# A change to a kernel

A Trainium2 kernel in raw Bass. Each change is traced through the code before it is run; then its result is given, and at the end why.

## The inputs

From the reference program:

~~~python
D_MODEL = 1024
BATCH = 1
SEQ = 512
DEPTH = 1
D_MIX = D_MODEL
DIFF_WIDTH = D_MIX // 2
DIFF_HEADS = 4
DIFF_QK_DIM = 64
DIFF_V_DIM = DIFF_WIDTH // DIFF_HEADS
NSA_WIDTH = D_MIX - DIFF_WIDTH
NSA_HEADS = 8
NSA_HEAD_DIM = NSA_WIDTH // NSA_HEADS
NSA_KV_HEADS = 2
NSA_GROUP = NSA_HEADS // NSA_KV_HEADS
CMP_BLOCK = 32
CMP_STRIDE = 16
CMP_HIDDEN = 256
SEL_BLOCK = 64
SEL_TOPK = 8
N_LOCAL_BLOCKS = 2
FORCE_BONUS = 1000.0
WINDOW = 512
Q_BLOCK = 128
SEL_Q_BLOCK = 32
RMS_EPS = 1e-6
NEG_BIG = -1e30
COL_DIFF_Q = DIFF_HEADS * 2 * DIFF_QK_DIM
COL_DIFF_K = DIFF_HEADS * 2 * DIFF_QK_DIM
COL_DIFF_V = DIFF_WIDTH
COL_DIFF_Z = DIFF_WIDTH
COL_NSA_Q = NSA_WIDTH
COL_NSA_KV = 6 * NSA_KV_HEADS * NSA_HEAD_DIM
COL_NSA_Z = NSA_WIDTH
COL_NSA_GATE = 3 * NSA_HEADS
IN_COLS = COL_DIFF_Q + COL_DIFF_K + COL_DIFF_V + COL_DIFF_Z + COL_NSA_Q + COL_NSA_KV + COL_NSA_Z + COL_NSA_GATE
D_CONV = 512
CONV_K = 3
N_HEADS = 8
HEAD_DIM = 64
D_ATTN = N_HEADS * HEAD_DIM
N_IDX_HEADS = 8
def setup_inputs(seed=0):
    out = dict(first_inputs(seed))
    for name, value in second_inputs(seed + 1).items():
        if name != "x":
            out[name + "_2"] = value
    return out
def setup_inputs(seed=0):
    import zlib
    import numpy as np
    out = dict(_drawn_inputs(seed))
    spreads = {}
    factors = {'norm_g': 2.673,
     'diff_q_norm_g': 4.71,
     'diff_k_norm_g': 5.756,
     'diff_lambda_q1': 34.09,
     'diff_lambda_k2': 3.112,
     'diff_subln_g': 4.824,
     'nsa_q_norm_g': 8.0,
     'nsa_k_norm_g': 8.0,
     'cmp_pos': 3.667,
     'cmp_b1': 8.0,
     'g_mix_2': 2.696,
     'b_gate_2': 8.0,
     'g_ffn_2': 11.792,
     'g_final_2': 7.745,
     'rel_bias_2': 3.434}
    for name, (base, spread) in spreads.items():
        noise = np.random.default_rng([zlib.crc32(name.encode()), seed]).standard_normal(out[name].shape)
        drawn = base * np.exp(spread * noise) if base else spread * noise
        out[name] = __import__('jax').numpy.asarray(drawn.astype(out[name].dtype))
    for name, factor in factors.items():
        out[name] = (out[name] * factor).astype(out[name].dtype)
    return out
~~~

## The kernel

This version passes the check below. Parts that the changes do not touch are left out, as marked.

~~~python
import math
from collections import Counter
from contextlib import ExitStack
import concourse.bass as bass
import numpy as np
from concourse import mybir
P = 128
T = 512
D = 1024
NT = T // P
ND = D // P
DH = 64
# ... lines 13 to 38 left out
R_NORM, R_MIX, R_FFN, R_BGATE, R_CONV, R_B1, R_POS = 0, 8, 16, 24, 40, 52, 56
R_GDQ, R_GDK, R_GNQ, R_GKC, R_GKS, R_GKW, R_GSUB = 88, 89, 90, 91, 92, 93, 94
NROWS = 95
# ... lines 42 to 65 left out
        self.c0, self.m, self.kind, self.idx = c0, m, kind, idx
class Unit:
    def __init__(self, name, parts, nk, width, tiles, k0=0, first=True, last=True, act=False, token=False):
        self.name, self.parts, self.nk, self.width, self.tiles = name, parts, nk, width, tiles
# ... lines 70 to 79 left out
def build(nc, a, out):
# ... lines 81 to 85 left out
    def feature_unit(name, w, c0, kind, j):
        return Unit(name, [(rows_of(w, 0, ND, c0 + 256 * j, 256), 0, 256)], ND, 256,
                    [Tile(0, P, kind, 2 * j), Tile(P, P, kind, 2 * j + 1)])
    def token_units(name, w, c0, kind, half, ktiles=ND, act=False):
# ... lines 90 to 93 left out
        tiles = [Tile(0, P, kind, (half, i)) for i in range(NT)]
        return [Unit(name, [(rows_of(w, s, end - s, c0, 512), 0, 512)], end - s, 512, tiles, k0=s, first=s == 0,
                     last=end == ktiles, act=act, token=True)
                for s, end in zip(starts, starts[1:] + [ktiles])]
    def two_parts(name, c0, c1, kind):
        return Unit(name, [(rows_of(w1in, 0, ND, C_KV + c0, 128), 0, 128),
                           (rows_of(w1in, 0, ND, C_KV + c1, 128), 128, 128)], ND, 256,
# ... lines 101 to 104 left out
    kv_u = Unit("cmp_kv", [(rows_of(w1in, 0, ND, C_KV, 256), 0, 256)], ND, 256,
                [Tile(0, P, "cmp", 0), Tile(P, P, "cmp", 1)])
    nk_u, nv_u = two_parts("nsa_k", 256, 512, "kd"), two_parts("nsa_v", 384, 640, "vd")
    nv_u.tiles, nv_u.token = [Tile(0, P, "vd", i) for i in range(NT)], True
    dv_u = [Unit("diff_v", [(rows_of(w1in, 0, ND, C_DV, 256), 0, 256)], ND, 256,
# ... lines 110 to 116 left out
    kik_u = Unit("k_ik_v_iw", [(rows_of(w2in, 0, ND, C_K, 64), 0, 64), (rows_of(w2in, 0, ND, C_IK, 64), 64, 64),
                               (rows_of(w2in, 0, ND, C_V, 64), 128, 64), (rows_of(w2in, 0, ND, C_IW, 8), 192, 8)], ND, 200,
# ... lines 119 to 124 left out
    out2_u = (token_units("out_2", a["w_out_2"][0], 0, "residual", 0)
              + token_units("out_2", a["w_out_2"][0], 512, "residual", 1))
    FFN_STEPS = DFF // 256
    FFN_PIECES = ND * 256 // PIECE
    PLAIN_STEPS = 2
    FAST_STEPS = FFN_STEPS - PLAIN_STEPS
    ffn_u = [Unit("ffn", None, ND, 256, None) for _ in range(2 * PLAIN_STEPS)]
# ... lines 132 to 162 left out
    order = (dq_u[:1] + [kv_u] + dk_u[:1] + dq_u[1:] + dk_u[1:] + nq_u + [nk_u] + dv_u + [nv_u] + nz_u + z_u
             + out1_u + iq_u + [kik_u] + q_u + cb_u + cc_u + cx_u + gate_u + branch_u + out2_u + ffn_u + down_u)
# ... lines 165 to 167 left out
    for n, u in enumerate(order):
# ... lines 169 to 174 left out
        u.hi_n = ND * 256 // PIECE if u in hi_in_pieces else 1
# ... lines 176 to 243 left out
    def follow(u):
        group = [t for t in u.tiles if t.kind in NORM + AUX_COPY]
# ... lines 246 to 260 left out
    def split_ahead(u, nxt, size):
# ... lines 262 to 267 left out
        for n, o in enumerate(range(0, ND * 256, PIECE)):
# ... lines 269 to 274 left out
    def project(us, banks, size, before=None):
        for u in us:
            started = False
            for j, t in enumerate(u.tiles):
                if u.first:
                    t.bank, t.waits = take(banks)
                for k in range(0, u.nk, size):
# ... lines 282 to 289 left out
                    unit_end = end and j == len(u.tiles) - 1
                    half_read = t is gate_u[-1].tiles[-1] and not end
# ... lines 292 to 300 left out
                    if end and u.last:
                        evacuated(t)
                        if t.kind == "branch_b" and t.idx < 4:
                            split_source("merged", t.idx)
                    tick()
            if u.last:
                follow(u)
                fresh[0] = None
    fresh, last_gate_half, turned_last = [None], [None], [None]
    norms_so_far = [0]
    h_hi_at, h_lo_at = {}, {}
    def split_high(what, m):
        h_hi_at[what, m] = ("h_hi_done", upto("h_hi_done"))
        emit("split_high", what=what, m=m)
    def split_low(what, m):
        h_lo_at[what, m] = ("h_lo_done", upto("h_lo_done"))
        emit("split_low", what=what, m=m, hi=h_hi_at[what, m][1])
    def split_source(what, m):
        split_high(what, m)
        split_low(what, m)
    def transposed_norm(gain, banks):
        ts = []
        for k in range(ND):
            t = Tile(0, P, "transpose", k)
            t.bank = banks[k % (ND - 1)]
            t.waits = left[t.bank]
            t.done = upto("tile_done")
            t.hi = upto("h_hi_done")
            h_hi_at[gain, k] = ("h_hi_done", t.hi)
            h_lo_at[gain, k] = ("h_lo_done", upto("h_lo_done"))
            left[t.bank] = [h_lo_at[gain, k]]
            ts.append(t)
        emit("transpose_norm", gain=gain, nth=norms_so_far[0], tiles=ts)
# ... lines 334 to 339 stand in the diff
                dsa=[Job("dsa", parts) for g in range(0, DSA_HEADS // 2, 2) for parts in steps_of(g)])
    for g in range(0, NSA_HEADS // 2, 2):
        jobs["nsa"] += [Job("nsa", ((g + n, NT - 1),), compressed=True) for n in range(2)]
        jobs["nsa"] += [Job("nsa", parts, br) for br in range(2) for parts in steps_of(g)]
    for js in jobs.values():
        scored = [j for j in js if not j.compressed]
        for g in {g for j in scored for g, _ in j.parts}:
            of_g = [j for j in scored if any(g == g_ for g_, _ in j.parts)]
            of_g[0].new.append(g)
            of_g[-1].done.append(g)
    sub_n = t_n = job_n = pair_n = 0
    t_end = []
    for which in ("diff", "nsa", "dsa"):
        for j in jobs[which]:
            j.n, j.r, j.t, j.pair = job_n, sub_n, t_n, pair_n
            j.nt = 1 if which == "diff" else 2
            job_n += 1
            sub_n += 0 if j.compressed else 2
            t_n += j.nt
            pair_n += which != "diff" and not j.compressed
            t_end += [job_n] * j.nt
    pt_at, pt_count = [], Counter()
    for which in ("diff", "nsa", "dsa"):
        for j in jobs[which]:
            for c in range(j.nt):
                name = "pt_dve" if j in jobs["nsa"][-3:] and c == 1 else "pt_done"
                pt_count[name] += 1
                pt_at.append((name, pt_count[name]))
    nsa_last = jobs["nsa"][-4:]
    alternate = {nsa_last[1].t + c: nsa_last[0].t + c for c in range(2)}
    alternate.update({nsa_last[3].t + c: nsa_last[1].t + c for c in range(2)})
    turned_before = {nsa_last[n].t + c: nsa_last[n - 2].t + c for n in (2, 3) for c in range(2)}
    sub_job = [j for which in ("diff", "nsa", "dsa") for j in jobs[which] for _ in range(0 if j.compressed else 2)]
# ... lines 373 to 401 left out
    RING4, RING2 = (0, 1, 2, 3), (0, 1)
# ... lines 403 to 405 left out
        t.bank, t.waits = 6, left[6] + left[7]
# ... lines 407 to 415 left out
    project(dq_u[:1] + [kv_u] + dk_u[:1], RING4, 4, small_arrays)
# ... lines 417 to 425 left out
    project(dq_u[1:] + dk_u[1:], RING4, 4)
# ... lines 427 to 438 left out
    project(nq_u, RING4, 4)
    later(3, lambda: scores(0))
    later(7, lambda: scores(1))
    project([nk_u], RING4, 4)
    turn[RING4] = 2
    project(dv_u, RING4, 8)
    turn[RING4] = 0
# ... lines 446 to 478 left out
        t.bank, t.waits = take(RING2)
        t.done = upto("tile_done")
        t.ve = upto("mix_done")
# ... lines 482 to 511 left out
    def banks_after(last, ring):
        b = ring[turn[ring] % len(ring)]
        return [x for x in (4, 5, 6, 7, 0, 1, 2, 3) if x not in (b, last)] + [last]
    transposed_norm(R_MIX, banks_after(out1_u[-1].tiles[-1].bank, RING4))
    AUXB[0] = (4, 5)
    project(iq_u + [kik_u], RING4, 4)
    project(q_u[:1], RING4, 4)
# ... lines 519 to 524 left out
            if at_index[0] < 3 * DSA_HEADS // 2:
                emit("index", m=at_index[0])
                at_index[0] += 1
        if at_index[0] == 3 * DSA_HEADS // 2:
            at_index[0] += 1
            emit("select")
    project(q_u[1:] + cb_u, RING4, 4, index)
    project(cc_u + cx_u, RING4, 4)
    pieces = [0]
    def among_gates():
        n = pieces[0]
        pieces[0] += 1
        if n < 4:
            emit("convolve", m=n)
        if n in (12, 14, 16) or n >= 18:
            attend("dsa")
        if n == 31:
            for m in range(4):
                split_source("branches", m)
    project(gate_u[:2], RING4, 4, among_gates)
    project(gate_u[2:], RING2, 4, among_gates)
    attend("dsa", steps_left["dsa"])
    left[3] = left[6] = pt_at[t_n - 2:t_n]
    left[2] = left[7] = [("o_out", (NSA_HEADS + DSA_HEADS) // 2)]
    left[4] = left[5] = [("lg_done", sub_n)]
    last_gate, last_gate_evac = count["tile_done"], count["sc_evac"]
    for m in range(4, 8):
        split_source("branches", m)
    fresh[0] = "branches"
    project(branch_u[:2], RING4, 4)
    fresh[0] = "branches"
    project(branch_u[2:], RING4, 4)
    for m in range(4, ND):
        split_source("merged", m)
# ... lines 559 to 565 stand in the diff
    emit("ffn", **ffn_at)
    count["tile_done"] += 4 * PLAIN_STEPS
    fresh[0] = None
    left[0], left[1] = [("gsilu", 2 * PLAIN_STEPS - 1)], [("gsilu", 2 * PLAIN_STEPS)]
    left[2], left[3] = [("act_done", 2 * PLAIN_STEPS - 1)], [("act_done", 2 * PLAIN_STEPS)]
    for j, u in enumerate(ffn_u):
        u.used = ("tile_done", ffn_at["tile"] + 2 * j + 2)
    turn[RING4] = 0
    project(down_u, RING4, 4)
    flush()
    units_before_ffn = order[:ffn_u[0].n]
    merged_tiles = out2_u[0].tiles + out2_u[-1].tiles
    ctx = ExitStack()
    with ctx:
        def sb(name, shape, dt=F32):
            return ctx.enter_context(nc.sbuf_tensor(name, shape, dt))
        def sem(name):
            return ctx.enter_context(nc.semaphore(name))
        const = sb("const", [P, K_END])
        col = sb("col", [P, NROWS])
        relb = sb("relb", [BUCKETS, DSA_HEADS])
        lam_in = sb("lam_in", [P, 4, DH])
        cmp_w2 = sb("cmp_w2", [P, 2, 2, DH])
        raw = sb("raw", [P, 2, 2048])
        w_hi = sb("w_hi", [P, 2, 2048], F32R)
        w_lo = sb("w_lo", [P, 2, 2048], F32R)
        h_hi = sb("h_hi", [P, ND, T], F32R)
        h_lo = sb("h_lo", [P, ND, T], F32R)
        xres = sb("xres", [P, NT, D])
        with nc.sbuf_tensor("pool", [P, 16384], F32) as pool, nc.sbuf_tensor("zs", [P, NT, D], F32) as zs:
            pass
        below_sums = sb("below_sums", [P, 12288])
        token_sums = sb("token_sums", [P, 8, 1024], F32R)
# ... lines 599 to 653 left out
        split_sources = dict(mix=[mix(k) for k in range(ND)],
                             branches=[ya[:, m, :] for m in range(4)] + [ot2[:, m, :] for m in range(4)],
                             merged=[gate(m) for m in range(ND)])
# ... lines 657 to 666 left out
        bank = [ctx.enter_context(nc.psum_tensor(f"bank{j}", [P, T], F32)) for j in range(8)]
# ... lines 668 to 691 left out
        def turned_free(t):
            if t in turned_before:
                return t_end[turned_before[t]]
            return 0 if t in alternate or t < PRING else t_end[t - PRING]
        const_in, w0_in = sem("const_in"), sem("w0_in")
        first_in, small_in, w1_in = sem("first_in"), sem("small_in"), [sem(f"w1_in{j}") for j in range(4)]
        x_in = [sem(f"x_in{i}") for i in range(NT)]
        raw_in = [sem("raw_in0"), sem("raw_in1")]
        hi_done, lo_done, part_done, tile_done = sem("hi_done"), sem("lo_done"), sem("part_done"), sem("tile_done")
        lo_dve = sem("lo_dve")
        sc_evac, ve_evac, res_done, branch_done = sem("sc_evac"), sem("ve_evac"), sem("res_done"), sem("branch_done")
        col_tr, col_done, setup_done, eps_done = sem("col_tr"), sem("col_done"), sem("setup_done"), sem("eps_done")
        lam_dot, lam_exp, zero_done = sem("lam_dot"), sem("lam_exp"), sem("zero_done")
        second_square = sem("second_square")
        squares, base_done, roots, xn_done = sem("squares"), sem("base_done"), sem("roots"), sem("xn_done")
        h_hi_done, h_lo_done = sem("h_hi_done"), sem("h_lo_done")
        square_hi, square_lo, ones_done = sem("square_hi"), sem("square_lo"), sem("ones_done")
        aux_in, aux_done, aux_root, aux_copied = sem("aux_in"), sem("aux_done"), sem("aux_root"), sem("aux_copied")
        recip_done, norm_done, kd_done = sem("recip_done"), sem("norm_done"), sem("kd_done")
        dve_step = sem("dve_step")
        s_done, lg_done, ex_done, p_done = sem("s_done"), sem("lg_done"), sem("ex_done"), sem("p_done")
        scale_done, tr_done, pt_done, pv_done = sem("scale_done"), sem("tr_done"), sem("pt_done"), sem("pv_done")
        pt_dve = sem("pt_dve")
        diff_evac, o_out, mix_done = sem("diff_evac"), sem("o_out"), sem("mix_done")
        flat_done, hid_mm, hid_done, kc_mm = sem("flat_done"), sem("hid_mm"), sem("hid_done"), sem("kc_mm")
        hid_copied, hid_turned = sem("hid_copied"), sem("hid_turned")
        kc_squares, kc_avg, kc_root, kc_done = sem("kc_squares"), sem("kc_avg"), sem("kc_root"), sem("kc_done")
        cmp_s_done, cmp_lg_done, cmp_ex_done, cmp_p_done = sem("cmp_s_done"), sem("cmp_lg_done"), sem("cmp_ex_done"), sem("cmp_p_done")
        diff_sums, diff_root, diff_recip, diff_out = sem("diff_sums"), sem("diff_root"), sem("diff_recip"), sem("diff_out")
        table_in, rows_mm = sem("table_in"), sem("rows_mm")
        rows_done, scratch_in, bias_in = sem("rows_done"), sem("scratch_in"), sem("bias_in")
        ix_s, ix_relu, ix_acc, topk_done = sem("ix_s"), sem("ix_relu"), sem("ix_acc"), sem("topk_done")
        conv_done = sem("conv_done")
# ... lines 725 to 731 stand in the diff
        gain_done, recip_last, y_act = sem("gain_done"), sem("recip_last"), sem("y_act")
        gfin_in, y_done, out_done = sem("gfin_in"), sem("y_done"), sem("out_done")
        bias_dram = nc.dram_tensor("bias_dram", [DSA_HEADS, BIASW], F32, kind="Internal").ap()
        by_name = dict(hi_done=hi_done, lo_done=lo_done, lo_dve=lo_dve, aux_in=aux_in, ve_evac=ve_evac, sc_evac=sc_evac, hid_done=hid_done, res_done=res_done,
                       branch_done=branch_done, aux_root=aux_root, aux_done=aux_done, aux_copied=aux_copied,
                       norm_done=norm_done, cmp_lg_done=cmp_lg_done, h_lo_done=h_lo_done,
                       h_hi_done=h_hi_done, col_done=col_done,
                       rows_done=rows_done, mix_done=mix_done, gsilu=gsilu, act_done=act_done, part_done=part_done,
                       tile_done=tile_done, diff_evac=diff_evac, pt_done=pt_done, pt_dve=pt_dve, lg_done=lg_done, o_out=o_out, ix_relu=ix_relu, kc_done=kc_done,
                       kc_squares=kc_squares)
        def wait_free(engine, waits):
            for name, value in waits:
                engine.wait_ge(by_name[name], value)
        def slot(t, n, u):
            return t[:, n % 2, 0:u.nk * u.width].rearrange("p (k c) -> p k c", c=u.width)
        def act_pieces(u):
            o = 4 * (u.act0 % 2)
            return [(o + k, u.k0 + k, 1) for k in range(u.nk)] if u.act0 == 0 else [(o, u.k0, u.nk)]
        def act_done_at(u, j):
            return j + 1 if u.act0 == 0 else down_u[0].nk + u.act0
        def squares_at(nth, half, i):
            return max(i, 1) if nth == 0 else NT - 1 + 2 * NT * (nth - 1) + NT * half + i + 1
        def normed_at(nth, i):
            return (NT + 2) * nth + i + 1
        gains = dict(dq=lambda idx: st[:, ST_GDQ + idx:ST_GDQ + idx + 1], dk=lambda idx: col[:, R_GDK:R_GDK + 1],
                     nq=lambda idx: st[:, ST_GNQ + idx:ST_GNQ + idx + 1], kd=lambda idx: col[:, R_GKS + idx:R_GKS + idx + 1])
        dests = dict(dq=dq, dk=dk, nq=nq, kd=kda)
        def operands(job, c, g, i):
            rows = slice(DH * c, DH * c + DH)
            toks = slice(P * i, P * i + P)
            n = P * (i + 1)
            if job.which == "diff":
                return dq[rows, g, toks], dk[rows, g, 0:n]
# ... lines 765 to 782 left out
        h_f32, t3_f32 = region(4096, ND, T), region(8192, 4, 256)
        b11, b12 = h_f32[:, 0:4, 0:256], h_f32[:, 0:4, 256:T]
        b21, b22 = h_f32[:, 4:8, 0:256], h_f32[:, 4:8, 256:T]
# ... lines 786 to 790 left out
        def _(sp):
# ... lines 792 to 801 left out
            def small_loads():
                rows = [(R_MIX, a["g_mix_2"][0].rearrange("(r c) -> r c", c=P)),
                        (R_FFN, a["g_ffn_2"][0].rearrange("(r c) -> r c", c=P)),
# ... lines 805 to 877 left out
        def _(pool_e):
# ... lines 879 to 897 left out
            for kind, e in plan:
                if kind == "split" and e["u"].lo_by == "lo_done":
                    split_lo(e["u"])
                    if e["u"] is dv_u[-1]:
                        finish(nk_u.tiles[1])
# ... lines 903 to 906 left out
                if kind == "finish" and e["t"] is not nk_u.tiles[1]:
# ... lines 908 to 915 left out
                if kind == "ffn":
                    n0 = e["n"]
                    def ffn_lo(n, value):
                        pool_e.wait_ge(hi_done, value)
                        for o in range(0, ND * 256, PIECE):
# ... lines 921 to 953 left out
        def _(sc):
            act_fn = nc.scalar.activation
            def split_first(o):
                sc.wait_ge(raw_in[0] if o >= ND * 128 else w0_in, 16)
                act_fn(w_hi[:, 0, o:o + PIECE], raw[:, 0, o:o + PIECE], ACT.Copy).then_inc(hi_done, 1)
            def split_hi(u, cols):
# ... lines 960 to 962 left out
                act_fn(w_hi[:, u.n % 2, cols], raw[:, u.n % 2, cols], ACT.Copy).then_inc(hi_done, 1)
            def split_act_hi(u):
# ... lines 965 to 968 left out
                for o, k, nk in act_pieces(u):
                    act_fn(h_hi[:, o:o + nk, :], act[:, k:k + nk, :], ACT.Copy).then_inc(a_hi_done, 1)
            def evacuate(t):
# ... lines 972 to 975 left out
                if kind == "hidden":
                    sc.wait_ge(hid_turned, t.done)
                    for j in range(2):
                        act_fn(hid[:, idx, j, :], bank[6 + j][:, 0:2 * NCMP], ACT.Silu,
                               bias=col[:, R_B1 + 2 * idx + j:R_B1 + 2 * idx + j + 1]).then_inc(hid_done, 1)
                    return
                sc.wait_ge(tile_done, t.done)
                if kind in NORM + AUX_COPY:
# ... lines 984 to 986 left out
                    act_fn(scratch(t), src, ACT.Square if kind in NORM else ACT.Copy).then_inc(aux_in, 1)
                    if kind in NORM:
                        if t.nth == 1:
                            sc.wait_ge(rows_done, 2)
                            sc.wait_ge(const_in, 16)
                            act_fn(ones_r[:, :], ones, ACT.Copy).then_inc(ones_done, 1)
# ... lines 993 to 995 left out
                        act_fn(squares_r[:, 2 * (idx % 2), :], scratch(t), ACT.Copy).then_inc(square_hi, 1)
                if kind in ("z", "nz"):
# ... lines 998 to 1000 left out
                    act_fn(mix(idx + (4 if kind == "nz" else 0)), src, ACT.Tanh, scale=0.5).then_inc(sc_evac, 1)
                if kind == "vd":
                    act_fn(vd[:, :, idx, :], src[:, 0:256].rearrange("p (b c) -> p b c", b=2), ACT.Copy).then_inc(sc_evac, 1)
                if kind == "dv":
                    act_fn(dv[:, idx[1], 0:256], src[:, 0:256], ACT.Copy).then_inc(sc_evac, 1)
                if kind == "dv_ng":
                    act_fn(dv[:, idx[1], 256:T], src[:, 0:256], ACT.Copy)
                    act_fn(ngt[:, idx[1], :], src[:, 256:280], ACT.Tanh, scale=0.5).then_inc(sc_evac, 1)
                if kind == "iq":
                    act_fn(iq[:, idx, :], src, ACT.Copy).then_inc(sc_evac, 1)
                if kind == "q2":
                    act_fn(q2[:, idx, :], src, ACT.Copy, scale=-(DH ** -0.5)).then_inc(sc_evac, 1)
                if kind in ("cb", "cc", "cx"):
                    dst = dict(cb=ya, cc=cc, cx=cx)[kind][:, idx, :]
                    act_fn(dst, src, ACT.Copy).then_inc(sc_evac, 1)
                if kind == "gate":
# ... lines 1017 to 1020 left out
                    act_fn(gate(idx), src, ACT.Tanh, scale=0.5, bias=col[:, R_BGATE + idx:R_BGATE + idx + 1])\
# ... lines 1022 to 1026 left out
            def scaled(i):
                x = zs[:, i, 0:D if i < NT - 2 else LAST_COLS]
                sc.wait_ge(recip_last, i + 1)
                act_fn(x, x, ACT.Copy, scale=st[:, ST_RR + i:ST_RR + i + 1]).then_inc(y_act, 1)
# ... lines 1031 to 1033 left out
            def last_rows(half, i, res):
# ... lines 1035 to 1044 left out
                if half:
                    sc.wait_ge(squares, seen)
                    sc.wait_ge(base_done, 4 if i == NT - 1 else 3)
                    act_fn(st[:, ST_RS + i:ST_RS + i + 1], st[:, o:o + 1], ACT.Sqrt, scale=1.0 / D,
# ... lines 1049 to 1051 left out
            def row(nth, half, i, res):
                part = slice(0, D) if nth == 0 else slice(512 * half, 512 * half + 512)
                o = (ST_SS2 if half else ST_SS) + i
                if nth == 0:
# ... lines 1056 to 1058 left out
                    if i == 1:
                        sc.wait_ge(second_square, 1)
                        act_fn(st[:, ST_RS + i:ST_RS + i + 1], st[:, o:o + 1], ACT.Sqrt, scale=1.0 / D, bias=eps).then_inc(roots, 1)
# ... lines 1062 to 1071 left out
                if half:
# ... lines 1073 to 1075 left out
                    act_fn(st[:, ST_RS + i:ST_RS + i + 1], st[:, o:o + 1], ACT.Sqrt, scale=1.0 / D,
                           bias=st[:, ST_BASE + i:ST_BASE + i + 1] if nth > 0 else eps).then_inc(roots, 1)
            def attend(which, k):
                js = jobs[which]
                if which == "diff" and 0 <= k - LAG - 2 < len(js):
                    job = js[k - LAG - 2]
                    sc.wait_ge(pv_done, job.n + 1)
                    for p, (g, i) in enumerate(job.parts):
                        ins = act_fn(oacc[:, i, P * g:P * g + P], bank[DIFF_O[job.n % 2]][:, P * p:P * p + P], ACT.Copy,
                                     scale=stat(ST_C2, job, 0, p))
                    ins.then_inc(diff_evac, 1)
                if 0 <= k - LAG < len(js):
# ... lines 1088 to 1091 left out
                    for c in range(job.nt):
# ... lines 1093 to 1098 left out
                        act_fn(turned(t)[0:rows, 0:w], turned_bank(t, c)[0:rows, 0:w], ACT.Copy).then_inc(pt_done, 1)
                if k < len(js) and not js[k].compressed:
                    job = js[k]
                    for c in range(2):
                        sc.wait_ge(lg_done, job.r + c + 1)
                        for p in range(len(job.parts)):
                            x = L[:, (job.r + c) % LRING, columns(job, p)]
                            ins = act_fn(x, x, ACT.Exp, scale=-1.0, bias=stat(ST_MN, job, c, p),
# ... lines 1107 to 1115 left out
            def split_source_hi(what, m):
# ... lines 1117 to 1127 left out
                if what == "merged":
                    sc.wait_ge(branch_done, ND + m + 1)
                    sc.wait_ge(tile_done, branch_u[1].tiles[-1].done if m < 4 else branch_u[3].tiles[-1].done)
                act_fn(h_hi[:, m, :], split_sources[what][m], ACT.Copy).then_inc(h_hi_done, 1)
            sc.dma_start(ident, a["const"][:, K_IDENT:K_IDENT + P]).then_inc(first_in, 16)
            sc.dma_start(vec_rows[R_NORM:R_NORM + ND, :], a["norm_g"][0].rearrange("(r c) -> r c", c=P)).then_inc(first_in, 16)
            sc.dma_start(relb[:, :], a["rel_bias_2"]).then_inc(table_in, 16)
            sc.dma_start(onehot, a["onehot"]).then_inc(table_in, 16)
            for kind, e in plan:
# ... lines 1137 to 1149 left out
                if kind == "transpose_norm":
                    if e["nth"] == 0:
                        sc.wait_ge(col_done, 1)
                    for t in e["tiles"]:
# ... lines 1154 to 1157 left out
                        act_fn(h_hi[:, t.idx, :], bank[t.bank][:, :], ACT.Copy,
                               scale=col[:, e["gain"] + t.idx:e["gain"] + t.idx + 1]).then_inc(h_hi_done, 1)
# ... lines 1160 to 1165 left out
                if kind == "values":
                    sc.wait_ge(kc_mm, 2)
                    act_fn(vc[0:NCMP, :, :].rearrange("p a b -> p (a b)"), bank[VALUE_BANK][0:NCMP, 0:2 * DH], ACT.Copy)\
                        .then_inc(kc_squares, 1)
                if kind == "cmp" and e["part"] == 2:
# ... lines 1171 to 1173 left out
                    act_fn(lc, lc, ACT.Exp, scale=-1.0).then_inc(cmp_ex_done, 1)
                if kind == "diff_norm" and e["m"] == 0:
                    sc.wait_ge(diff_sums, DIFF_HEADS * NT)
                    act_fn(st[:, ST_DSS + 16:ST_DSS + 32], st[:, ST_DSS:ST_DSS + 16], ACT.Sqrt, scale=1.0 / P,
# ... lines 1178 to 1188 left out
                if kind == "ffn":
                    n0, t0 = e["n"], e["tile"]
                    def up_hi(f):
# ... lines 1192 to 1196 left out
                        act_fn(w_hi[:, (n0 + 1) % 2, :], raw[:, (n0 + 1) % 2, :], ACT.Copy).then_inc(hi_done, 1)
# ... lines 1198 to 1203 left out
                    def high(f, i, first=False):
                        j, b, _ = fast[i]
                        if first:
                            sc.wait_ge(tile_done, t0 + (2 if i < 4 else 4))
                        else:
                            sc.wait_ge(product_done, f * FAST + (i + 1 - RING))
                        if sums_before(i):
                            sc.wait_ge(weight_sum, f * WEIGHT_SUMS + sums_before(i))
                        else:
                            sc.wait_ge(block_in[j][b], f * 16 + 16)
                        act_fn(ring(w_hi, i), weight_block(j, b), ACT.Copy).then_inc(fast_hi, 1)
                    def fast_step(f, last=False):
                        for p in range(FAST):
                            if p in (0, 1, 4, 5):
                                sc.wait_ge(product_done, f * FAST + (p + 1))
                                if p == 0:
                                    sc.wait_ge(merged_done, f * MERGES + 1)
                                dst = {0: L[:, 2, 0:256], 1: L[:, 3, 0:256], 4: L[:, 6, 0:256], 5: L[:, 6, 256:T]}[p]
                                act_fn(dst, bank[{0: 5, 1: 7, 4: 0, 5: 2}[p]][:, 0:256], ACT.Copy).then_inc(fast_copy, 1)
                            if p == 9:
                                sc.wait_ge(merged_done, f * MERGES + 6)
                                act_fn(L[:, 2, :], L[:, 2, :], ACT.Silu).then_inc(fast_silu, 1)
                            if p == 10:
                                sc.wait_ge(merged_done, f * MERGES + 7)
                                act_fn(L[:, 4, 256:T], L[:, 4, 256:T], ACT.Silu).then_inc(fast_silu, 1)
                            if p == 13 and last:
                                sc.wait_ge(raw_in[n0 % 2], ffn_u[2].arrived)
                                sc.wait_ge(product_done, FAST * (FAST_STEPS - 1) + 11)
                                act_fn(w_hi[:, n0 % 2, :], raw[:, n0 % 2, :], ACT.Copy).then_inc(hi_done, 1)
                            if p == 13:
                                sc.wait_ge(product_done, f * FAST + 13)
                                act_fn(L[:, 4, 0:256], bank[4][:, 0:256], ACT.Silu).then_inc(fast_silu, 1)
                            if p + RING < FAST:
                                high(f, p + RING)
# ... lines 1238 to 1243 stand in the diff
                    for t in (3, 1, 2, 4):
                        sc.wait_ge(t_sum, {3: 1, 1: 2, 2: 3, 4: 4}[t])
                        sc.wait_ge(tile_done, ffn_last.done)
                        act_fn(token_sum(t, 0), t_f32[t], ACT.Copy).then_inc(t_hi, 1)
                    for i in range(1, RING):
                        high(0, i, first=True)
                    with sc.Fori(0, FAST_STEPS - 1) as f:
                        fast_step(f)
                    fast_step(FAST_STEPS - 1, last=True)
                    up_hi(1)
                    gates(1)
                    sc.wait_ge(raw_in[n0 % 2], ffn_u[2].arrived + 16)
                    sc.wait_ge(tile_done, t0 + 6)
                    act_fn(w_hi[:, n0 % 2, :], raw[:, n0 % 2, :], ACT.Copy).then_inc(hi_done, 1)
                    split_act_hi(down_u[0])
        @block.vector
        def _(ve):
            v = nc.vector
            count_, sums_ = [0], [0]
            def chain(ins):
                ins.then_inc(dve_step, 1)
                count_[0] += 1
                ve.wait_ge(dve_step, count_[0])
            def spread(x, *dims):
                return bass.AP(x.tensor, x.offset, [list(x.ap[0])] + [list(d) for d in dims])
            v.memset(eps, EPS).then_inc(eps_done, 1)
            ve.wait_ge(col_tr, 1)
            v.tensor_copy(col[:, 0:ND], bank[COL_BANK][:, 0:ND]).then_inc(col_done, 1)
            def small_arrays():
                ve.wait_ge(small_in, 16 * N_SMALL)
                ve.wait_ge(col_tr, 2)
                v.tensor_copy(col[:, ND:NROWS], bank[COL_BANK][:, ND:NROWS]).then_inc(col_done, 1)
                ve.wait_ge(col_done, 2)
                for r, base in ((R_GNQ, 0), (R_GDQ, 4)):
                    v.tensor_scalar(st[:, ST_GNQ + base:ST_GNQ + base + 4], const[:, K_STEP + base:K_STEP + base + 4],
                                    col[:, r:r + 1], -(DH ** -0.5), ALU.mult, ALU.mult)
                v.tensor_scalar(col[:, R_BGATE:R_BGATE + 16], col[:, R_BGATE:R_BGATE + 16], 0.5, None, ALU.mult)
                v.tensor_scalar(col[:, R_GSUB:R_GSUB + 1], col[:, R_GSUB:R_GSUB + 1], 0.5 * (1.0 - LAM_INIT), None, ALU.mult)
                for j in range(2):
                    v.tensor_tensor_reduce(out=lam_in[:, 2 * j, :], in0=lam_in[:, 2 * j, :], in1=lam_in[:, 2 * j + 1, :],
                                           scale=1.0, scalar=0.0, op0=ALU.mult, op1=ALU.add,
# ... lines 1285 to 1290 left out
            def evacuate(t):
# ... lines 1292 to 1303 left out
                if kind == "residual":
                    half, i = idx
                    x = xres[:, i, 512 * half:512 * half + 512]
                    if t is down_u[-1].tiles[-1]:
# ... lines 1308 to 1320 left out
                if kind == "cmp":
# ... lines 1322 to 1328 left out
                    for s in range(2):
                        first = shifted[:, idx, 0, CMP_STRIDE * s:CMP_STRIDE * s + 1]
                        g = col[:, R_POS + NPAIR * idx + 8 * s:R_POS + NPAIR * idx + 8 * s + 1]
# ... lines 1332 to 1368 left out
            def convolve(m):
                if m == 0:
                    ve.wait_ge(sc_evac, cx_u[1].tiles[1].sc)
                w = [col[:, R_CONV + 4 * k + m:R_CONV + 4 * k + m + 1] for k in range(3)]
# ... lines 1373 to 1378 left out
            def logits(job):
                for c in range(2):
# ... lines 1381 to 1385 left out
                    for p, (g, i) in enumerate(job.parts):
# ... lines 1387 to 1397 left out
                        ins = v.tensor_tensor_reduce(out=x, in0=src, in1=bias, scale=factor, scalar=3e38, op0=ALU.add,
# ... lines 1399 to 1435 left out
            def outputs(job):
                if job.which == "diff":
                    ve.wait_ge(diff_evac, job.n + 1)
                    for g, i in job.parts:
# ... lines 1440 to 1445 left out
                        v.tensor_tensor_reduce(out=dq_junk(n), in0=x, in1=x, scale=1.0, scalar=0.0, op0=ALU.mult, op1=ALU.add,
                                               accum_out=st[:, o:o + 1]).then_inc(diff_sums, 1)
                    return
                for g in job.done:
                    O = bank[O_BANKS[g % 2]]
                    ve.wait_ge(pv_done, job.n + 1)
                    if job.which == "nsa":
                        z = mix(4 + g)
                        ve.wait_ge(ve_evac, nz_u[g // 2].tiles[g % 2].ve)
# ... lines 1455 to 1459 left out
            def attend(which, k):
                js = jobs[which]
                if k == 0 and which == "diff":
                    ve.wait_ge(scratch_in, 16)
                    ve.wait_ge(norm_done, nk_u.tiles[1].normed)
# ... lines 1465 to 1550 left out
            def row(nth, half, i, res):
                if nth == 0:
                    if i == 0:
                        ve.wait_ge(x_in[1], 16)
                        v.tensor_tensor_reduce(out=zs[:, 1, :], in0=xres[:, 1, :], in1=xres[:, 1, :], scale=1.0, scalar=0.0,
# ... lines 1556 to 1576 left out
            for kind, e in plan:
                if kind == "split" and e["of"].act and e["of"].act0 + 1 < len(down_u):
                    split_act_lo(down_u[e["of"].act0 + 1])
                    if len(down_u) // 2 <= e["of"].act0 < len(down_u) // 2 + NT:
                        i = e["of"].act0 - len(down_u) // 2
                        gained(0, i, down_u[0].tiles[i].res)
# ... lines 1583 to 1601 left out
                if kind == "keys" and e["part"] == 2:
                    ve.wait_ge(kc_root, 1)
                    chain(v.reciprocal(kc[:, :], kc[:, :]))
                    v.scalar_tensor_tensor(kc_t[:, :], bank[KEY_BANK][:, 0:2 * NCMP], col[:, R_GKC:R_GKC + 1], kc[:, :],
# ... lines 1606 to 1613 left out
                if kind == "heads_gained":
                    t = e["t"]
                    ve.wait_ge(tile_done, t.done)
                    ve.wait_ge(ve_evac, z_u[t.idx // 2].tiles[t.idx % 2].ve)
                    v.scalar_tensor_tensor(mix(t.idx), bank[t.bank][:, :], col[:, R_GSUB:R_GSUB + 1], mix(t.idx),
# ... lines 1619 to 1626 left out
                if kind == "transpose_norm":
                    for t in e["tiles"]:
                        g = col[:, e["gain"] + t.idx:e["gain"] + t.idx + 1]
                        ve.wait_ge(h_hi_done, t.hi)
                        v.scalar_tensor_tensor(h_lo[:, t.idx, :], bank[t.bank][:, :], g, h_hi[:, t.idx, :].bitcast(F32),
                                               ALU.mult, ALU.subtract).then_inc(h_lo_done, 1)
                if kind == "small_arrays":
                    ve.wait_ge(const_in, 16)
                    small_arrays()
                if kind == "index":
                    i, w = 1 + e["m"] // 4, P * (2 + e["m"] // 4)
                    for r in (2 * e["m"], 2 * e["m"] + 1):
                        h = r % DSA_HEADS
                        ve.wait_ge(ix_relu, r + 1)
                        src = L[:, r % 4, 0:w]
                        if h == 0:
                            v.scalar_tensor_tensor(work_of(i), src, iw[:, i, h:h + 1], mask[:, causal_window(i)],
                                                   ALU.mult, ALU.subtract).then_inc(ix_acc, 1)
                        else:
                            ve.wait_ge(ix_acc, r)
                            v.scalar_tensor_tensor(work_of(i), src, iw[:, i, h:h + 1], work_of(i),
                                                   ALU.mult, ALU.add).then_inc(ix_acc, 1)
                if kind == "select":
                    ve.wait_ge(ix_acc, 3 * DSA_HEADS)
                    v.tensor_copy(pm_of(0), mask[:, causal_window(0)])
                    for _ in range(TOPK // 8):
                        for i in range(1, NT):
                            ins = v.max(st[:, ST_TOP + 8 * (i - 1):ST_TOP + 8 * i], work_of(i))
                        chain(ins)
                        for i in range(1, NT):
                            ins = v.match_replace(work_of(i), st[:, ST_TOP + 8 * (i - 1):ST_TOP + 8 * i], work_of(i), TAKEN)
                        chain(ins)
                    for i in range(1, NT):
                        ins = v.tensor_scalar(pm_of(i), work_of(i), TAKEN / 2, BIG, ALU.is_gt, ALU.mult)
                    ins.then_inc(topk_done, 1)
                if kind == "ffn":
                    t0 = e["tile"]
                    def gated(f, j, x):
                        ve.wait_ge(tile_done, f * 4 + (t0 + j + 3))
# ... lines 1666 to 1676 stand in the diff
                        ve.wait_ge(t_sum, 2)
                        v.tensor_tensor(b22, b22, b12, ALU.subtract).then_inc(t_sum, 1)
                        ve.wait_ge(t_sum, 3)
                        v.tensor_tensor(b21, b21, b22, ALU.subtract).then_inc(t_sum, 1)
                    def token_low(n):
                        t = (3, 1, 2, 4)[n]
                        ve.wait_ge(t_hi, n + 1)
                        v.tensor_tensor(token_sum(t, 1), t_f32[t], token_sum(t, 0).bitcast(F32), ALU.subtract).then_inc(t_lo, 1)
                    def split_fast(f, i):
                        j, b, _ = fast[i]
                        ve.wait_ge(fast_hi, f * FAST + (i + 1))
                        v.tensor_tensor(ring(w_lo, i), weight_block(j, b), ring(w_hi, i).bitcast(F32), ALU.subtract)\
                            .then_inc(fast_lo, 1)
                    def merge(f, p):
                        g1, u1, g2, u2, p5 = (L[:, n, :] for n in (2, 3, 4, 5, 6))
                        left_, right = slice(0, 256), slice(256, T)
                        if p in (2, 3, 6, 7, 8, 9, 10, 11, 13):
                            ve.wait_ge(product_done, f * FAST + (p + 1))
                        if p == 2:
                            ve.wait_ge(fast_copy, f * 4 + 1)
                            v.tensor_tensor(g1[:, left_], bank[4][:, left_], g1[:, left_], ALU.add).then_inc(merged_done, 1)
                        if p == 3:
                            ve.wait_ge(fast_copy, f * 4 + 2)
                            v.tensor_tensor(u1[:, left_], bank[6][:, left_], u1[:, left_], ALU.add).then_inc(merged_done, 1)
                        if p == 6:
                            ve.wait_ge(fast_copy, f * 4 + 3)
                            v.tensor_tensor(g1[:, right], bank[4][:, left_], p5[:, left_], ALU.add).then_inc(merged_done, 1)
                        if p == 7:
                            ve.wait_ge(fast_copy, f * 4 + 4)
                            v.tensor_tensor(u1[:, right], bank[6][:, left_], p5[:, right], ALU.add).then_inc(merged_done, 1)
                        if p == 8:
                            ve.wait_ge(merged_done, f * MERGES + 4)
                            v.tensor_tensor(g1[:, right], g1[:, right], bank[1][:, left_], ALU.add).then_inc(merged_done, 1)
                        if p == 9:
# ... lines 1711 to 1757 left out
        def _(pe):
# ... lines 1759 to 1773 left out
            def matmuls(u, t, j, ks, end, part, fresh):
# ... lines 1775 to 1780 left out
                if u is down_u[-1] and t is u.tiles[-1]:
# ... lines 1782 to 1786 left out
                for n, (k, p) in enumerate(products):
# ... lines 1788 to 1801 left out
                    if fresh is not None and j == 0 and p < 2:
                        wait_free(pe, [(h_hi_at, h_lo_at)[p][fresh, u.k0 + k]])
# ... lines 1804 to 1839 left out
            def score(job):
# ... lines 1841 to 1844 left out
                for g in job.new:
                    if job.which == "diff":
                        pe.wait_ge(norm_done, max(u.tiles[g % 2].normed for u in (dq_u[g // 2], dk_u[g // 2])))
                    if job.which == "nsa":
                        pe.wait_ge(kd_done, 2)
                        pe.wait_ge(norm_done, max(nk_u.tiles[1].normed, nq_u[g // 2].tiles[g % 2].normed))
# ... lines 1851 to 1884 left out
            def values(job, enter):
# ... lines 1886 to 1902 left out
                if job.compressed:
                    O = bank[O_BANKS[job.g % 2]]
                    if job.g == 0:
                        pe.wait_ge(sc_evac, nv_u.tiles[-1].sc)
# ... lines 1907 to 1924 left out
            def attend(which, k, enter):
                js = jobs[which]
                if which == "dsa" and k == 0:
                    pe.wait_ge(ix_relu, 3 * DSA_HEADS)
                    pe.wait_ge(sc_evac, q_u[1].tiles[-1].sc)
                    pe.wait_ge(ve_evac, kik_u.tiles[0].ve)
                    pe.wait_ge(aux_copied, kik_u.tiles[1].copied)
# ... lines 1932 to 1982 left out
            def cmp_scores(b, waits):
                wait_free(pe, waits)
                pe.wait_ge(kc_done, 1)
                pe.wait_ge(norm_done, nq_u[b].tiles[1].normed)
# ... lines 1987 to 1996 left out
            for n in range(22):
# ... lines 1998 to 2003 left out
                if n == 9:
                    pe.wait_ge(first_in, 32)
                    nc.tensor.transpose(bank[COL_BANK][:, 0:ND], vec_rows[0:ND, :], ident[0:ND, 0:ND]).then_inc(col_tr, 1)
            for kind, e in plan:
# ... lines 2008 to 2025 left out
                if kind == "transpose_norm":
                    nth, ts = e["nth"], e["tiles"]
                    ts = ts[:-1]
                    for i in range(2):
                        pe.wait_ge(xn_done, normed_at(nth, i))
                        for t in ts[:-1]:
# ... lines 2032 to 2034 left out
                    wait_free(pe, ts[-1].waits)
                    for i in range(2):
                        turn_block(ts[-1], i)
                    pe.wait_ge(xn_done, normed_at(nth, 2))
                    for t in ts:
                        turn_block(t, 2)
                    for t in ts:
# ... lines 2042 to 2057 left out
                if kind == "index_starts":
                    pe.wait_ge(sc_evac, iq_u[1].tiles[-1].sc)
                    pe.wait_ge(ve_evac, kik_u.tiles[0].ve)
# ... lines 2061 to 2070 left out
                if kind == "ffn":
                    t0, n0 = e["tile"], e["n"]
                    def ffn_step(f, first=False):
                        for j in range(2):
                            if f:
                                pe.wait_ge(merged_done, MERGES * FAST_STEPS + 1)
                            for m in range(2):
# ... lines 2078 to 2082 left out
                                products = [(k, p) for k in range(ND) for p in range(3)]
                                if fresh_tile:
                                    products = fresh_order(range(ND))
                                for n, (k, p) in enumerate(products):
# ... lines 2087 to 2089 left out
                                    if fresh_tile and n == 3 * ND // 2:
                                        turn_last(ffn_last)
                                    if fresh_tile and p < 2:
                                        wait_free(pe, [(h_hi_at, h_lo_at)[p][R_FFN, k]])
# ... lines 2094 to 2106 left out
                    def fast_step(f):
                        for i, (j, _, m) in enumerate(fast):
# ... lines 2109 to 2115 left out
                            if i in (4, 6, 12):
                                pe.wait_ge(t_lo, {4: 2, 6: 3, 12: 4}[i])
# ... lines 2118 to 2152 left out
~~~

## The check

Each version is built for the chip and then run in the instruction-level simulator with its race detector on. The run must end, and the outputs must be finite and agree with the reference within bounds. A version can fail by a data race, a semaphore race, a deadlock, NaN or inf, wrong values, a read of memory that it has not written, or a refusal by the build. The simulator fills memory that was never written with NaN and refuses most reads of bytes that still belong to an earlier tile.

## Change 1, to the kernel above

~~~diff
--- before.py
+++ after.py
@@ -334,6 +334,7 @@
         norms_so_far[0] += 1
         fresh[0] = gain
         turned_last[0] = ts[-1]
+        return ts
     def steps_of(g):
         return ((g, 0), (g, 2)), ((g, 3),), ((g, 1), (g + 1, 1)), ((g + 1, 0), (g + 1, 2)), ((g + 1, 3),)
     jobs = dict(diff=[Job("diff", parts) for h in range(0, DIFF_HEADS, 2) for parts in steps_of(h)], nsa=[],
@@ -559,7 +560,9 @@
     fresh[0] = "merged"
     turn[RING4] = 0
     project(out2_u, RING4, 4)
-    transposed_norm(R_FFN, banks_after(out2_u[-1].tiles[-1].bank, RING4))
+    ffn_turns = transposed_norm(R_FFN, banks_after(out2_u[-1].tiles[-1].bank, RING4))
+    kept_turns = [t for t in ffn_turns if t.bank >= 4 and t.bank != ffn_turns[-1].bank]
+    print([(t.idx, t.bank) for t in ffn_turns])
     ffn_last, turned_last[0] = turned_last[0], None
     ffn_at = dict(tile=count["tile_done"], n=ffn_u[0].n, waits=[left[b] for b in range(4)])
     assert ffn_u[0].n == out2_u[-1].n + 1
@@ -725,7 +728,7 @@
         gsilu, act_done, a_hi_done, a_lo_done = sem("gsilu"), sem("act_done"), sem("a_hi_done"), sem("a_lo_done")
         ffn_half = sem("ffn_half")
         block_in = [[sem(f"block_in{j}{b}") for b in range(4)] for j in range(2)]
-        h_sum, t_sum, t_hi, t_lo = sem("h_sum"), sem("t_sum"), sem("t_hi"), sem("t_lo")
+        h_sum, t_sum, t_hi, t_lo, h_copied = sem("h_sum"), sem("t_sum"), sem("t_hi"), sem("t_lo"), sem("h_copied")
         weight_sum, fast_hi, fast_lo = sem("weight_sum"), sem("fast_hi"), sem("fast_lo")
         product_done, merged_done, fast_silu, fast_copy = sem("product_done"), sem("merged_done"), sem("fast_silu"), sem("fast_copy")
         last_half, last_res = sem("last_half"), sem("last_res")
@@ -1238,6 +1241,10 @@
                             elif not last:
                                 high(f + 1, p + RING - FAST)
                     up_hi(0)
+                    for t in kept_turns:
+                        wait_free(sc, [h_lo_at[R_FFN, t.idx]])
+                        act_fn(h_f32[:, t.idx, :], bank[t.bank][:, :], ACT.Copy,
+                               scale=col[:, R_FFN + t.idx:R_FFN + t.idx + 1]).then_inc(h_copied, 1)
                     gates(0)
                     act_fn(st[:, ST_RS + NT:ST_RS + NT + 1], eps, ACT.Copy).then_inc(fast_silu, 1)
                     high(0, 0, first=True)
@@ -1666,11 +1673,12 @@
                         ve.wait_ge(gsilu, f * 2 + (j + 1))
                         v.tensor_tensor(x, bank[2 + j][:, :], L[:, j, :], ALU.mult).then_inc(act_done, 1)
                     def token_sums_of_h():
-                        for k in range(ND):
+                        for k in (t.idx for t in ffn_turns if t not in kept_turns):
                             wait_free(ve, [h_hi_at[R_FFN, k], h_lo_at[R_FFN, k]])
                             ins = v.tensor_tensor(h_f32[:, k, :], h_hi[:, k, :].bitcast(F32), h_lo[:, k, :].bitcast(F32), ALU.add)
                         ins.then_inc(h_sum, 1)
                         ve.wait_ge(h_sum, 1)
+                        ve.wait_ge(h_copied, len(kept_turns))
                         v.tensor_tensor(t3_f32, b22, b12, ALU.subtract).then_inc(t_sum, 1)
                         ve.wait_ge(t_sum, 1)
                         v.tensor_tensor(b12, b12, b11, ALU.subtract).then_inc(t_sum, 1)
~~~

### Trace

1. Hunks in order.
   - `transposed_norm` now returns `ts`, a list of eight tiles.
   - `ffn_turns` and `kept_turns` are formed and a print is added. `kept_turns` selects by bank number.
   - Semaphore `h_copied` is added.
   - ScalarE, between `up_hi(0)` and `gates(0)`, gets one Copy per kept tile. It reads `bank[t.bank]`, scales by a `col` column and writes `h_f32[:, t.idx, :]`.
   - VectorE's `token_sums_of_h` skips the kept tiles and waits for `h_copied` to reach `len(kept_turns)`.

2. Which tiles are kept? `turn[RING4] = 0` precedes `project(out2_u, RING4, 4)`. Two halves of four tiles take banks 0,1,2,3,0,1,2,3, so the last bank is 3 and the next is 0. `banks_after` gives [4,5,6,7,1,2] + [3], seven banks. With `banks[k % (ND - 1)]`, tiles 0 to 7 get 4,5,6,7,1,2,3,4. `ffn_turns[-1].bank` is 4. Tile 0 has its bank rewritten by tile 7, and the condition `t.bank != ffn_turns[-1].bank` drops tile 0 as well as tile 7. The kept tiles are 1,2,3 in banks 5,6,7.

3. Names and list identity. PE does `ts = ts[:-1]`, which rebinds a local and leaves the returned list whole. `kept_turns`, `ffn_turns` and `h_f32` all belong to scopes that enclose the engine functions. The earlier R_MIX call ignores the return value. Both generators compare the same Tile objects. Nothing here breaks the build.

4. Coverage of `h_f32`. VectorE loops over 0,4,5,6,7 and ScalarE over 1,2,3, so all eight rows are written once. The last VectorE add is k=7 and carries `h_sum`. `ve.wait_ge(h_sum, 1)` follows, then `ve.wait_ge(h_copied, 3)`. ScalarE increments three times: after tile 1 it is 1, after tile 2 it is 2, after tile 3 it is 3. Only then does VectorE read `b22`, `b12` (rows 4–7 and 0–3). The count matches, and the copies stand outside the `Fori`, so they run once.

5. Are the copied values right? The old sum was `h_hi + h_lo`, with `h_hi` written as the bank times the gain column and `h_lo` as `bank * g - h_hi`. The new row is the bank times `col[:, R_FFN + t.idx]`, indices 17 to 19, the same column that `e["gain"] + t.idx` names. The difference is only the rounding of the low part. The row stays in F32, and `token_sum` is split afterwards from it. Values stay within rounding.

6. Is the bank complete when ScalarE reads it, and does VectorE read it at the same time? PSUM rules in the Trainium skill make even two readers of one bank and quadrant collide. Each copy first waits on `h_lo_at[R_FFN, t.idx]`. Its value is `upto("h_lo_done")` for that tile, and the increment hangs on the VectorE instruction that reads `bank[t.bank]`. VectorE has left bank 5 before ScalarE enters it, and likewise 6 and 7. VectorE's next reads are banks 1,2,3,4, then banks 2 and 3 through `gated`. No shared bank remains.

7. Could PE overwrite bank 5, 6 or 7 before the copy? The plain step takes its waits from `left[b] for b in range(4)`, and `gated` reads `bank[2 + j]`, so plain tiles use banks 0–3. `turn_last(ffn_last)` writes bank 4. The fast products do reuse the others: the evacuations put product 0 in bank 5, product 1 in 7, product 2 in 4 and product 3 in 6. Product 0 needs its block of the weights, whose high part comes from `high(0, 0, first=True)`, placed after the three copies and after `gates(0)` on ScalarE. ScalarE's queue is strict FIFO, and the code already relies on a last instruction's increment covering its predecessors, as with `h_sum`. The PE wait itself lies in left-out lines, but a product must wait for its operand, since ScalarE produces that operand's high part here. The copies are therefore finished before product 0. For product 3 in bank 6 and product 1 in bank 7 the margin is larger.

8. Is the destination free that early? The F32 rows occupy region offset 4096 to 8191, inside the 12288 words of `below_sums`, whereas `zs` overlays the end of `token_sums` (16384 + 4096 = 12288 + 8192). The late turn of tile 7 reads normalised tokens. The later line `sc.wait_ge(tile_done, ffn_last.done)` guards `token_sum` writes, which places those tokens under `token_sums`, not under `h_f32`. Older users of the region were consumed before the output projection. The `h_lo` of tile 1 depends on transposes of all row blocks, which depend on the residuals, which depend on that projection. VectorE formerly wrote row 0 after waiting on `h_hi_at[R_FFN, 0]` and `h_lo_at[R_FFN, 0]`, an equal condition. The placement of `token_sums_of_h` in VectorE's stream is left out, so a hidden extra wait there cannot be checked.

9. Can the new waits close a cycle? ScalarE waits for `h_lo` of tiles 1–3. VectorE makes these in its `transpose_norm` entry, before its ffn entry, needing `h_hi` that ScalarE issued in its own earlier entry. Tile 7 is turned mid-way through PE's first plain tile, yet no kept tile needs it. VectorE then waits for `h_copied`, which needs ScalarE past `up_hi(0)`. The body of that function is partly left out, but it splits plain weights from `raw`, whose data come by DMA. Nothing printed ties it to the token sums. `gates(0)` comes after the copies and delays nothing they need. No loop appears.

10. Operands. ScalarE may read PSUM and write SBUF; [128, 512] F32 fills exactly one bank; a per-partition scale on Copy is used in the same form for `h_hi`. One more semaphore still fits, judged from the declarations. No buffer is added.

11. Weighing. The riskiest new access is the ScalarE read of banks 5–7, kept longer than before. It is closed against VectorE by the `h_lo_at` wait and against PE by `high(0, 0, first=True)` coming later in ScalarE's order. The residual doubt is in the left-out PE waits and the earlier write into `h_f32`. The forecast is a pass.

Verdict before the run: it passes the check (chance of passing: 84 in 100).

### Result

The version passed the check.

## Why change 1 passed

A near version failed with a data race:

~~~text
PsumBankConflict: PSUM bank conflict (core 0): Activation READ(bank7) and the earlier DVE READ(bank7) both use PSUM bank 7, partitions 0-31, and nothing orders them: the earlier instruction is DVE instruction #947 and engine Activation is only synchronized with DVE instructions through #946.
[cut]
~~~

From that version to this one:

~~~diff
--- before.py
+++ after.py
@@ -1243,4 +1243,5 @@
                     up_hi(0)
                     for t in kept_turns:
+                        wait_free(sc, [h_lo_at[R_FFN, t.idx]])
                         act_fn(h_f32[:, t.idx, :], bank[t.bank][:, :], ACT.Copy,
                                scale=col[:, R_FFN + t.idx:R_FFN + t.idx + 1]).then_inc(h_copied, 1)
~~~

The easiest break is the new ScalarE read of `bank[t.bank]`. `kept_turns` holds tiles 1, 2, 3 in banks 5, 6, 7, and VectorE reads the same banks to make `h_lo`. Two engines reading one bank and quadrant need an order: the message calls it a conflict, and the Trainium skill's PSUM page says colliding reads raise an error and return wrong data. The line `wait_free(sc, [h_lo_at[R_FFN, t.idx]])` supplies it, because the awaited increment is attached to the VectorE instruction `v.scalar_tensor_tensor(h_lo[:, t.idx, :], bank[t.bank][:, :], ...)`.

The near version lacked only that wait. Its message reports an Activation read of bank 7 against DVE read #947, with ScalarE ordered only through #946. Bank 7 belongs to tile 3, so the pair is likely the copy of tile 3 and that tile's `h_lo` instruction; the message names no source line.

Against TensorE, the copies precede `high(0, 0, first=True)` on ScalarE, which prepares the first fast product; the printed evacuations place that product in bank 5. The TensorE wait on it is left out. On the VectorE side, three copies meet `ve.wait_ge(h_copied, len(kept_turns))` before `b22` and `b12` are read, and the other five rows are written by VectorE itself.

On a chip. No chip run of this version is shown, and a pass in the simulator leaves that open.

The trace in hindsight. The forecast was right. Step 6 decided it: it named the collision of two readers and the `h_lo_at` wait, which the near version's failure confirms. Recounted, the banks are 4,5,6,7,1,2,3,4, the kept tiles 1, 2, 3, the VectorE rows 0,4,5,6,7, and `h_copied` reaches 3, as steps 2 and 4 say. Step 7 inferred the TensorE wait before the first fast product, step 8 rested partly on left-out users of the region and on where `token_sums_of_h` stands, and step 9 on the left-out body of `up_hi`. The pass settles these for the simulator: no race, deadlock or wrong value arose.

To carry over. When a copy on one engine is added for a PSUM bank that another engine also only reads, check for a wait that covers that other read, such as one on its own completion increment. A wait reaching the instruction before it leaves the bank conflict open.
